# A change to a kernel

A Trainium2 kernel in raw Bass. Each change is traced through the code before it is run; then its result is given, and at the end why.

## The inputs

From the reference program:

~~~python
D_MODEL = 1024
BATCH = 1
SEQ = 512
DEPTH = 2
D_MIX = D_MODEL
DN_HEADS = 4
DN_DK = 128
DN_DV = 128
DN_CONV = 4
DN_CHUNK = 64
DN_WIDTH = DN_HEADS * DN_DV
DN_KEY_WIDTH = DN_HEADS * DN_DK
GLA_HEADS = 4
GLA_DK = 64
GLA_DV = 128
GLA_GATE_RANK = 16
GLA_TAU = 16.0
GLA_CHUNK = 16
GLA_WIDTH = GLA_HEADS * GLA_DV
GLA_KEY_WIDTH = GLA_HEADS * GLA_DK
IN_SIZES = (DN_KEY_WIDTH, DN_KEY_WIDTH, DN_WIDTH,
            DN_WIDTH,
            DN_HEADS, DN_HEADS,
            GLA_KEY_WIDTH, GLA_KEY_WIDTH, GLA_WIDTH,
            GLA_WIDTH,
            GLA_GATE_RANK)
D_IN_PROJ = 3 * 512 + 512 + 4 + 4 + 256 + 256 + 512 + 512 + 16
DEEPNORM_ALPHA = (2.0 * DEPTH) ** 0.25
DEEPNORM_BETA = (8.0 * DEPTH) ** -0.25
NORM_EPS = 1e-6
N_MIXERS = 3
BLOCK = 128
EPS = 1e-6
NEG = -1e30
SB_HEADS = 16
SB_HEAD_DIM = 64
DIL_GROUPS = ((128, 1), (512, 4), (2048, 16))
DIL_HEADS = 8
DIL_HEAD_DIM = 64
N_BUCKETS = 32
BUCKET_MAX_DIST = 2048
MLA_HEADS = 16
MLA_Q_RANK = 384
def setup_inputs(seed=0):
    out = dict(first_inputs(seed))
    for name, value in second_inputs(seed + 1).items():
        if name != "x":
            out[name + "_2"] = value
    return out
def setup_inputs(seed=0):
    import zlib
    import numpy as np
    out = dict(_drawn_inputs(seed))
    spreads = {}
    factors = {'gla_gate_b': 3.691, 'dn_norm_g': 7.785, 'gla_norm_g': 8.0}
    for name, (base, spread) in spreads.items():
        noise = np.random.default_rng([zlib.crc32(name.encode()), seed]).standard_normal(out[name].shape)
        drawn = base * np.exp(spread * noise) if base else spread * noise
        out[name] = __import__('jax').numpy.asarray(drawn.astype(out[name].dtype))
    for name, factor in factors.items():
        out[name] = (out[name] * factor).astype(out[name].dtype)
    return out
~~~

## The kernel

This version passes the check below. Parts that the changes do not touch are left out, as marked.

~~~python
import math
from collections import Counter, namedtuple
from contextlib import ExitStack, contextmanager
import numpy as np
import concourse.bass as bass
from concourse import mybir
F32 = mybir.dt.float32
F32R = mybir.dt.float32r
I32 = mybir.dt.int32
ALU = mybir.AluOpType
ACT = mybir.ActivationFunctionType
AX_X = mybir.AxisListType.X
P = 128
T = 512
D = 1024
KD = D // P
TT = T // P
LAYERS = 2
CHUNK = 2048
# ... lines 20 to 26 left out
OUT_CHUNKS = 4
HYBRID_CHUNKS = PROJ_CHUNKS + OUT_CHUNKS
SB_HEADS = 16
SB_CHUNKS = 12
DIL_HEADS = 8
# ... lines 32 to 54 left out
ROW_TILE = 32
ROW_TILES = P // ROW_TILE
# ... lines 57 to 64 left out
K_IDENT, K_ONES, K_NEGTRI, K_NEGONES, K_SPREAD = [P * n for n in range(5)]
# ... lines 66 to 107 left out
def sbuf(nc, name, shape, dtype):
    NAMES[name] += 1
    return nc.sbuf_tensor(f"{name}_{NAMES[name]}", shape, dtype)
@contextmanager
def phase(nc, *names, landed=()):
    stack = ExitStack()
    NAMES["phase"] += 1
    sems = {n: stack.enter_context(nc.semaphore(f"{n}_{NAMES['phase']}")) for n in names}
    for s in USED:
        nc.sync.sem_clear(s)
    for held in HELD:
        held.close()
    yield named(**sems)
    HELD[:] = [stack]
    USED[:] = [*sems.values(), *landed]
# ... lines 123 to 132 left out
def groups(eng, first, end, total, body):
    if first == 0:
        body(0)
        first = 1
# ... lines 137 to 147 left out
class Stream:
    def __init__(self, k, weights, base, chunks, cols, pieces, inputs, source, ahead, ready=0):
        self.ahead, self.next_landed = ahead, k.next_landed
        self.ready = ready
        self.raw, self.whi, self.wlo = k.raw, k.whi, k.wlo
        self.landed = k.landed
        self.weights, self.base, self.chunks, self.cols = weights, base, chunks, cols
# ... lines 155 to 158 left out
    def load(self, sp, s, between=None):
# ... lines 160 to 175 left out
        if self.ahead is not None:
            weights, index, cols = self.ahead
# ... lines 178 to 180 left out
    def input_high(self, act, s, first=0, end=None):
# ... lines 182 to 188 left out
    def input_low(self, dve, s, first=0, end=None):
# ... lines 190 to 193 left out
    def low(self, dve, s, c, u):
        dve.wait_ge(s.high, c + 1 - self.ready)
        dve.tensor_tensor(self.wlo[:, u, 0:self.cols], self.raw[:, u, 0:self.cols],
                          self.whi[:, u, 0:self.cols].bitcast(F32), ALU.subtract).then_inc(s.split, 1)
# ... lines 198 to 224 left out
    def feature_tile(self, pe, out, u, block0, blocks, k0, start, stop, split=None):
# ... lines 226 to 252 left out
    def products(self, pe, s, i, ps, freed=None, per_tile=1):
# ... lines 254 to 262 left out
    def token_products(self, pe, s, i, ps, tokens=None):
# ... lines 264 to 279 left out
def hybrid_projections(nc, k, layer, h, gla):
    ps, par, con, x = k.ps, h.par, k.con, k.x
# ... lines 282 to 287 left out
    with operands(nc, k, KD), ExitStack() as stack, phase(
# ... lines 289 to 320 left out
        with nc.Block() as block:
# ... lines 322 to 335 left out
            def _(pe):
                def pair(j):
# ... lines 338 to 348 left out
                    for hd in range(HEADS):
                        rows = slice(64 * (hd % 2), 64 * (hd % 2) + 64)
# ... lines 351 to 389 left out
                def small_rows(tiles):
                    for j in tiles:
                        if layer == 0 and j % (KD // 2) == 0:
                            pe.wait_ge(k.x_landed[j // (KD // 2)], 16)
                        part = slice(ROW_TILE * (j % ROW_TILES), ROW_TILE * (j % ROW_TILES + 1))
# ... lines 395 to 760 left out
def delta_gates(nc, k, h, a):
    ps, par, con = k.ps, h.par, k.con
    ident, incl = con[:, K_IDENT:K_IDENT + P], k.hcon[:, H_INCL:H_INCL + P]
    q, kk, v = h.qkv[:, 0:4], h.qkv[:, 4:8], h.qkv[:, 8:12]
    with ExitStack() as stack, phase(
# ... lines 766 to 774 left out
        with nc.Block() as block:
# ... lines 776 to 821 left out
            def _(pool):
                for n in range(HEADS):
                    pool.wait_ge(s.decay, n + 1)
                    pool.affine_select(out=decay[:, :, n], in_=decay[:, :, n], compare_op=ALU.is_ge, fill=0.0, base=0,
                                       pattern=[[0, TT], [1, P]], channel_multiplier=-1).then_inc(s.masked, 1)
# ... lines 827 to 878 left out
def solve(nc, k, layer, h, a):
    ps, con = k.ps, k.con
# ... lines 881 to 886 left out
    with ExitStack() as stack, phase(
# ... lines 888 to 904 left out
        with nc.Block() as block:
# ... lines 906 to 983 left out
            def _(dve):
                def first(t):
# ... lines 986 to 989 left out
                def update(n, t):
                    dve.wait_ge(s.both, 4 * (n - 1) + t + 1)
                    if n == last:
                        xu, new = xt[0:half, t, :, half:], both_bank(t, 1)[0:half, :, half:]
                    elif n == mid:
                        lo, hi = halves(0)
                        xl = x[hi, t, :, lo]
                        dve.tensor_tensor(xl, xl, both_bank(t, 0)[hi, :, lo], ALU.subtract).then_inc(s.inv, 1)
# ... lines 998 to 1000 left out
                        xu, new = xt[lo, t, :, hi], both_bank(t, 1)[lo, :, hi]
                    else:
                        xl = lower(x[:, t], n)
                        dve.tensor_tensor(xl, xl, lower(both_bank(t, 0), n), ALU.subtract).then_inc(s.inv, 1)
                        xu, new = upper(xt[:, t], n), upper(both_bank(t, 1), n)
                    dve.tensor_tensor(xu, xu, new, ALU.subtract).then_inc(s.inv_t, 1)
# ... lines 1007 to 1020 left out
def scans(nc, k, h, a, gla, squares):
    ps = k.ps
    with ExitStack() as stack, phase(nc, "zero", "carried", "rest", "solved", "values", "out", "out_copy", "added", "state",
# ... lines 1024 to 1026 left out
        end = TT - 1
        def bank(n):
            return ps[:, n].rearrange("p (h i) -> p h i", h=HEADS)
        with nc.Block() as block:
            @block.tensor
            def _(pe):
# ... lines 1033 to 1047 left out
                for t in range(TT):
# ... lines 1049 to 1074 left out
                    if t >= 1:
                        pe.wait_ge(s.out_copy, t)
# ... lines 1077 to 1083 left out
            def _(dve):
                dve.memset(gst[:], 0.0).then_inc(s.zero, 1)
                for t in range(TT):
                    if t:
                        dve.wait_ge(s.carried, t)
                        dve.tensor_tensor(z[:], a.vb[:, t], bank(0), ALU.subtract).then_inc(s.rest, 1)
                    if t == end:
                        break
                    old, new = states[t % 2], states[(t + 1) % 2]
                    dve.wait_ge(s.added, t + 1)
                    if t == 0:
                        dve.tensor_copy(new[:], bank(2)).then_inc(s.state, 1)
                    else:
                        dve.wait_ge(s.out, t)
                        for hd in range(HEADS):
                            dve.scalar_tensor_tensor(new[:, hd], old[:, hd], a.elast[:, hd, t:t + 1], bank(2)[:, hd],
                                                     ALU.mult, ALU.add).then_inc(s.state, 1)
                    dve.wait_ge(s.gla_added, t + 1)
                    if t == 0:
                        dve.wait_ge(s.zero, 1)
                        for y in range(2):
                            rows = slice(64 * y, 64 * y + 64)
                            dve.tensor_copy(gst.rearrange("p (f y) i -> p y f i", y=2)[rows, y],
                                            bank(4).rearrange("p (f y) i -> p y f i", y=2)[rows, y]).then_inc(s.gla_state, 1)
                        continue
                    dve.wait_ge(s.gla_out, t + 1)
                    for hd in range(HEADS):
                        rows = slice(64 * (hd % 2), 64 * (hd % 2) + 64)
# ... lines 1112 to 1115 left out
            def _(act):
                for t in range(TT):
# ... lines 1118 to 1122 left out
                    act.copy(h.qkv[:, 0:HEADS, t * P:(t + 1) * P], bank(3)).then_inc(s.out_copy, 1)
# ... lines 1124 to 1134 left out
def norms_and_output(nc, k, layer, h, squares):
    ps, con, par, x = k.ps, k.con, h.par, k.x
# ... lines 1137 to 1139 left out
    with operands(nc, k, KD), ExitStack() as stack, phase(
# ... lines 1141 to 1143 left out
        before = stack.enter_context(sbuf(nc, "residual_back", [P, KD, T], F32))
# ... lines 1145 to 1149 left out
        with nc.Block() as block:
# ... lines 1151 to 1188 left out
            def _(act):
                def inverse(j):
# ... lines 1191 to 1195 left out
                    act.activation(inv[:, j % 4], inv[:, j % 4], ACT.Exp, scale=-0.5).then_inc(s.inv_norm, 1)
# ... lines 1197 to 1220 left out
                act.activation(k.norm[:, 1], rest, ACT.Exp, scale=-0.5).then_inc(s.deviation, 1)
            @block.gpsimd
            def _(pool):
# ... lines 1224 to 1227 left out
                pool.tensor_tensor(some, x[:, 0], x[:, 1], ALU.add).then_inc(s.first_sum, 1)
# ... lines 1229 to 1241 left out
            def _(dve):
# ... lines 1243 to 1256 left out
                for tile in range(early):
                    dve.wait_ge(s.made, tile + 1)
                    dve.scalar_tensor_tensor(x[:, tile], before[:, tile], ALPHA, ps[:, tile],
                                             ALU.mult, ALU.add).then_inc(s.freed, 1)
# ... lines 1261 to 1264 left out
                def centred(tile):
                    if tile < early:
                        dve.tensor_tensor(x[:, tile], x[:, tile], middle, ALU.subtract).then_inc(s.centred, 1)
# ... lines 1268 to 1270 left out
                    dve.tensor_tensor(x[:, tile], before[:, tile], ps[:, tile], ALU.add).then_inc(s.centred, 1)
                def left_over(tile):
                    dve.tensor_tensor(x[:, tile], x[:, tile], k.norm[:, 0], ALU.subtract).then_inc(s.left_over, 1)
# ... lines 1274 to 1291 left out
                dve.scalar_tensor_tensor(rest, ps[:, 2], 1.0 / D, some, ALU.mult, ALU.subtract).then_inc(s.variance, 1)
# ... lines 1293 to 1299 left out
def add_squares(eng, s, sq, total, tiles=KD):
    for tile in range(1, tiles):
# ... lines 1302 to 1304 left out
        eng.tensor_tensor(total[:], total[:] if tile > 1 else sq[:, 0], sq[:, tile % 3], ALU.add).then_inc(s.added, 1)
def total_of_squares(pe, k, s, ready):
    ones = k.con[:, K_ONES:K_ONES + P]
# ... lines 1308 to 1311 left out
def inverse_root(act, k, ready, log_done, done, out=None):
    act.wait_ge(ready, 1)
    act.activation(k.norm[:, 0], k.ps[:, 7], ACT.Ln, bias=k.con[:, K_EPS:K_EPS + 1], scale=1.0 / D).then_inc(log_done, 1)
    act.wait_ge(log_done, 1)
    act.activation(k.norm[:, 0] if out is None else out, k.norm[:, 0], ACT.Exp, scale=-0.5).then_inc(done, 1)
def output_product(nc, k, weights, base, source, out, ahead):
    ps = k.ps
    chunks, per, banks = OUT_CHUNKS, 2, 4
    with operands(nc, k, KD), ExitStack() as stack, phase(
            nc, *GEMM, "square", "added", "out_sum", "inv_ln", "inv_out", "next_high", "next_low", landed=k.landed) as s:
        sq = stack.enter_context(sbuf(nc, "squares", [P, 3, T], F32))
        st = Stream(k, weights, base, chunks, CHUNK, per, KD, source, ahead)
        with nc.Block() as block:
# ... lines 1325 to 1328 left out
            def _(act):
                st.high(act, s, 0, 0)
                st.input_high(act, s)
                for c in range(1, chunks + 2):
                    if c < chunks:
                        st.high(act, s, c, c % 2)
                    elif c == chunks:
                        st.next_high(act, s)
                    if c >= 2:
                        for tile in range(per * (c - 2), per * (c - 1)):
# ... lines 1339 to 1348 left out
            def _(dve):
                st.low(dve, s, 0, 0)
                st.input_low(dve, s)
                for c in range(chunks):
# ... lines 1353 to 1356 left out
                    for n in range(per):
                        tile = per * c + n
# ... lines 1359 to 1364 left out
            def _(pe):
                st.wake(pe)
                for c in range(chunks):
                    pe.wait_ge(s.split, c + 1)
                    for n in range(per):
                        tile = per * c + n
# ... lines 1371 to 1375 left out
def hybrid_layer(nc, k, layer):
    with ExitStack() as stack:
        def sb(name, shape):
            return stack.enter_context(sbuf(nc, name, shape, F32))
# ... lines 1380 to 1384 left out
        with ExitStack() as inner:
            def sb2(name, shape):
                return inner.enter_context(sbuf(nc, name, shape, F32))
# ... lines 1388 to 1400 left out
def t5_buckets(dist):
    exact = N_BUCKETS // 2
    d = np.maximum(dist, 1).astype(np.float32)
    large = exact + (np.log(d / np.float32(exact)) / np.float32(math.log(BUCKET_MAX_DIST / exact))
                     * np.float32(N_BUCKETS - exact)).astype(np.int32)
    return np.where(dist < exact, dist, np.minimum(large, N_BUCKETS - 1))
def bucket_onehots():
    out = np.zeros((N_BUCKETS + 1, DIL_GROUPS, 384), np.float32)
    for g, rate in enumerate(DIL_RATES):
# ... lines 1410 to 1416 left out
def rms_norm(nc, k, m, gain, store):
    ps, x = k.ps, k.x
    ident = k.con[:, K_IDENT:K_IDENT + P]
    by_pool, by_tensor, by_vector = (0, 2, 4, 5), (1, 3, 6), (7,)
    with phase(nc, "scaled", "scaled_in_bank", "summed", "done", "done_act", "done_pool", "stored") as s:
        with nc.Block() as block:
            @block.sync
            def _(sp):
                for tiles, done in ((by_pool, s.done_pool), (by_vector, s.done)):
                    for n, j in enumerate(tiles):
# ... lines 1427 to 1430 left out
            def _(pe):
                for n, j in enumerate(by_tensor):
                    pe.matmul(ps[:, n], ident, x[:, j], start=True, stop=False)
                for n, j in enumerate(by_tensor):
# ... lines 1435 to 1437 left out
            def _(act):
                for n, j in enumerate(by_tensor):
# ... lines 1440 to 1444 left out
            def _(dve):
                for j in range(KD):
                    g = k.second[:, C_GAIN + gain * KD + j:C_GAIN + gain * KD + j + 1]
                    if j in by_vector:
# ... lines 1449 to 1451 left out
                        dve.tensor_tensor(x[:, j], x[:, j], ps[:, 4], ALU.add).then_inc(s.done, 1)
# ... lines 1453 to 1455 left out
            def _(pool):
                for j in by_pool:
                    pool.wait_ge(s.scaled, j + 1)
                    pool.tensor_tensor(x[:, j], x[:, j], m[:, j], ALU.add).then_inc(s.done_pool, 1)
def stick_projections(nc, k, squares, qk, v):
    ps, con, x = k.ps, k.con, k.x
    ones, eps, ident = con[:, K_ONES:K_ONES + P], con[:, K_EPS:K_EPS + 1], con[:, K_IDENT:K_IDENT + P]
# ... lines 1463 to 1467 left out
    with operands(nc, k, KD), ExitStack() as stack, phase(
            nc, *GEMM, "v_freed", "left_over", "scaled_x", "new_x", "square", "added", "x_sum", "inv_ln", "inv_norm", "turned", "column", landed=k.landed) as s:
        inv = stack.enter_context(sbuf(nc, "inverse_rms", [P, T], F32))
        col = stack.enter_context(sbuf(nc, "inverse_columns", [P, TT], F32))
# ... lines 1472 to 1474 left out
        with nc.Block() as block:
# ... lines 1476 to 1479 left out
            def _(pe):
                def freed(tile):
# ... lines 1482 to 1484 left out
                    elif last >= 0:
# ... lines 1486 to 1522 left out
            def _(act):
# ... lines 1524 to 1537 left out
                act.activation(inv[:], inv[:], ACT.Exp, scale=-0.5).then_inc(s.inv_norm, 1)
# ... lines 1539 to 1551 left out
            def _(dve):
                def evacuate(tile):
                    dve.wait_ge(s.made, tile + 1)
                    if tile < KD:
                        dve.scalar_tensor_tensor(qk[:, tile], bank(tile), 64 ** -0.5, inv[:], ALU.mult, ALU.mult) \
                            .then_inc(s.freed, 1)
                    else:
                        dve.tensor_tensor(qk[:, tile], bank(tile), inv[:], ALU.mult).then_inc(s.freed, 1)
                def in_low(j):
                    dve.wait_ge(s.new_x, j + 1)
                    dve.wait_ge(s.in_hi, j + 1)
                    dve.scalar_tensor_tensor(k.alo[:, j], x[:, j], gain(j), k.ahi[:, j].bitcast(F32), ALU.mult,
                                             ALU.subtract).then_inc(s.in_lo, 1)
                for j in range(KD):
                    if j >= 3:
                        dve.wait_ge(s.left_over, j - 2)
                    dve.tensor_tensor(x[:, j], x[:, j], k.norm[:, 1], ALU.mult).then_inc(s.scaled_x, 1)
                    if j + 3 < KD:
                        dve.tensor_tensor(x[:, j + 3], x[:, j + 3], k.norm[:, 0], ALU.subtract).then_inc(s.left_over, 1)
                    if j >= 1:
                        in_low(j - 1)
                    if j == 2:
                        st.low(dve, s, 1, 1)
                in_low(KD - 1)
                st.low(dve, s, 2, 0)
                dve.wait_ge(s.inv_norm, 1)
                for c in range(first_v):
                    if c >= 2:
                        st.low(dve, s, c + 1, (c + 1) % 2)
                    evacuate(2 * c)
                    evacuate(2 * c + 1)
                    if c == 4:
                        dve.wait_ge(s.turned, 1)
                        dve.tensor_copy(col[:], ps[:, 6].rearrange("p (t i) -> p t i", t=TT)[:, :, 0]).then_inc(s.column, 1)
                for c in range(first_v + 1, SB_CHUNKS):
                    st.low(dve, s, c, c % 2)
            @block.gpsimd
            def _(pool):
                for j in range(1, KD):
                    pool.wait_ge(s.square, j + 1)
                    if j > 1:
                        pool.wait_ge(s.added, j - 1)
                    pool.tensor_tensor(k.total[:], k.total[:] if j > 1 else squares[:, 0], squares[:, j], ALU.add) \
# ... lines 1595 to 1614 stand in the diff
                for g, w in enumerate(BIAS_WIDTH):
                    rows = bass.AP(k.bias_rows.tensor, g * DIL_HEADS * 384, [[384, DIL_HEADS], [0, P], [1, w]])
                    sp.dma_start(k.bias_by_row[g], rows).then_inc(s.bias_repeated, 16)
                sp.wait_ge(s.bias_repeated, 16 * DIL_GROUPS)
# ... lines 1619 to 1658 stand in the diff
                    if u >= 1:
                        values(u - 1)
                    if u + 3 < n_units:
                        scores(u + 3)
# ... lines 1663 to 1710 stand in the diff
                    if u >= 1:
# ... lines 1712 to 1738 stand in the diff
def feed_forward(nc, k, layer, m, ahead):
    ps, con, x = k.ps, k.con, k.x
    ones, eps = con[:, K_ONES:K_ONES + P], con[:, K_EPS:K_EPS + 1]
    taps = k.second[:, C_FTAP:C_FTAP + 2 * 3 * 2 * KF].rearrange("p (l w y c) -> p l w y c", l=2, w=3, y=2)
    bias = k.second[:, C_FBIAS:C_FBIAS + 2 * 2 * KF].rearrange("p (l y c) -> p l y c", l=2, y=2)
    half_chunks = DOWN_BLOCKS + KD
    chunks = 2 * half_chunks
    down_cols = DOWN_BLOCKS * P
    banks = 6
    catch_up = 5
    def is_up(c):
        return c % half_chunks < DOWN_BLOCKS
    def tiles_before(c):
        return sum(2 if is_up(m) else 1 for m in range(c))
    def gain(which, j):
        at = C_GAIN + (4 * layer + which) * KD + j
        return k.second[:, at:at + 1]
    with operands(nc, k, KD), ExitStack() as stack, phase(
            nc, "split", "high", "made", "freed", "in_hi", "in_lo", "x_sum", "x_ln", "inv_x", "scaled",
            "new_x", "x_square", "x_added", "first_half", "tap", "conv", "silu", "product", "h_hi", "h_lo", "square", "added",
            "out_sum", "inv_ln", "inv_out", "next_high", "next_low",
            landed=k.landed) as s:
        def sb(name, shape, dtype=F32):
            return stack.enter_context(sbuf(nc, name, shape, dtype))
        ahi, alo, raw, whi, wlo = k.ahi, k.alo, k.raw, k.whi, k.wlo
        hhi, hlo = sb("hidden_high", [P, DOWN_BLOCKS, T], F32R), sb("hidden_low", [P, DOWN_BLOCKS, T], F32R)
        up = sb("up_scaled", [P, 2, 2, T])
        y = sb("conv", [P, 2, 2, T])
        sq = up.rearrange("p a y t -> p (a y) t")
        inv_x = sb("inverse_rms", [P, T])
        def x_square(j):
            return (up if j < 4 else y)[:, j // 2 % 2, j % 2]
        def load(sp, c):
            if c > 2:
                sp.wait_ge(s.split, c - 2)
            if c >= chunks:
                weights, index, cols = ahead
                sp.dma_start(raw[:, c % 2, 0:cols], weights[index + c - chunks]).then_inc(k.next_landed[c % 2], 16)
            elif is_up(c):
# ... lines 1778 to 1782 left out
        def high(act, c):
            if c >= chunks:
                return
            if c == 1:
                act.wait_ge(k.landed[1], 16)
                act.copy(whi[:, 1, HALF:], raw[:, 1, HALF:]).then_inc(s.high, 1)
# ... lines 1789 to 1793 left out
            act.copy(whi[:, c % 2, 0:cols], raw[:, c % 2, 0:cols]).then_inc(s.high, 1)
        def low(dve, c):
            if c >= chunks:
                return
            if c == 1:
                dve.wait_ge(s.high, 1)
                dve.tensor_tensor(wlo[:, 1, HALF:], raw[:, 1, HALF:], whi[:, 1, HALF:].bitcast(F32),
                                  ALU.subtract).then_inc(s.split, 1)
                return
            cols = CHUNK if is_up(c) else down_cols
            dve.wait_ge(s.high, c)
            dve.tensor_tensor(wlo[:, c % 2, 0:cols], raw[:, c % 2, 0:cols], whi[:, c % 2, 0:cols].bitcast(F32),
                              ALU.subtract).then_inc(s.split, 1)
        def products(pe, q, c, block, hi, lo, start, stop):
            u = c % 2
            out = ps[:, q % banks]
            wh, wl = whi[:, u, block * P:(block + 1) * P], wlo[:, u, block * P:(block + 1) * P]
# ... lines 1811 to 1813 left out
        with nc.Block() as block:
# ... lines 1815 to 1819 left out
            def _(pe):
# ... lines 1821 to 1824 left out
                def down_block(c, b):
# ... lines 1826 to 1828 left out
                    elif c == chunks - 1 and b == KD - 1:
                        mm.then_inc(s.first_half, 1)
                for _ in range(WAKE):
                    pe.matmul(ps[:, 6], ones, con[:, 0:T], start=True, stop=True)
# ... lines 1833 to 1839 left out
                for c in range(2, chunks):
# ... lines 1841 to 1852 left out
                    elif at >= DOWN_BLOCKS + 2:
# ... lines 1854 to 1856 left out
                    elif at == DOWN_BLOCKS:
# ... lines 1858 to 1871 left out
            def _(act):
# ... lines 1873 to 1883 left out
                act.activation(inv_x[:], inv_x[:], ACT.Exp, scale=-0.5).then_inc(s.inv_x, 1)
# ... lines 1885 to 1890 left out
                for c in range(chunks):
                    half, at = c // half_chunks, c % half_chunks
                    q = tiles_before(c)
                    if is_up(c):
# ... lines 1895 to 1906 left out
                        elif c >= 5:
# ... lines 1908 to 1910 left out
                    else:
                        j = at - DOWN_BLOCKS
                        high(act, c + 2)
                        if c == chunks - 1 and ahead is not None:
                            act.wait_ge(k.next_landed[0], 16)
                            act.wait_ge(s.made, tiles_before(c))
                            act.copy(whi[:, 0], raw[:, 0]).then_inc(s.next_high, 1)
                            act.wait_ge(k.next_landed[1], 16)
                            act.wait_ge(s.first_half, 1)
                            act.copy(whi[:, 1, 0:HALF], raw[:, 1, 0:HALF]).then_inc(s.next_high, 1)
                        elif c == chunks - 1:
# ... lines 1922 to 1932 left out
            def _(pool):
                pool.wait_ge(s.split, 1)
                for j in range(1, KD):
# ... lines 1936 to 1938 left out
                    pool.tensor_tensor(k.total[:], k.total[:] if j > 1 else x_square(0), x_square(j), ALU.add) \
# ... lines 1940 to 1943 left out
            def _(dve):
                def in_low(j):
                    dve.wait_ge(s.in_hi, j + 1)
                    dve.scalar_tensor_tensor(alo[:, j], x[:, j], gain(2, j), ahi[:, j].bitcast(F32), ALU.mult,
                                             ALU.subtract).then_inc(s.in_lo, 1)
                for j in range(KD):
# ... lines 1950 to 1954 left out
                    dve.tensor_tensor(x[:, j], x[:, j], m[:, j], ALU.add).then_inc(s.new_x, 1)
# ... lines 1956 to 1965 left out
                def conv(n, yy):
                    dve.wait_ge(s.tap, 2 * n + yy + 1)
                    for back in (1, 2):
                        if back == 2:
                            dve.wait_ge(s.conv, 4 * n + 2 * yy + 1)
                        dve.scalar_tensor_tensor(y[:, n % 2, yy, back:], up[:, n % 2, yy, 0:T - back],
                                                 taps[:, layer, 2 - back, yy, n:n + 1], y[:, n % 2, yy, back:],
                                                 ALU.mult, ALU.add).then_inc(s.conv, 1)
                def h_low(n):
                    dve.wait_ge(s.h_hi, n + 1)
                    dve.tensor_tensor(hlo[:, n % DOWN_BLOCKS], y[:, n % 2, 0], hhi[:, n % DOWN_BLOCKS].bitcast(F32),
                                      ALU.subtract).then_inc(s.h_lo, 1)
                for c in range(chunks):
                    half, at = c // half_chunks, c % half_chunks
                    q = tiles_before(c)
                    if is_up(c):
# ... lines 1982 to 1989 left out
                        elif c >= 6:
# ... lines 1991 to 2004 left out
                    else:
                        j = at - DOWN_BLOCKS
                        low(dve, c + 1)
                        if c == chunks - 1 and ahead is not None:
                            dve.wait_ge(s.next_high, 1)
                            dve.tensor_tensor(wlo[:, 0], raw[:, 0], whi[:, 0].bitcast(F32), ALU.subtract) \
# ... lines 2011 to 2014 left out
                        else:
                            dve.tensor_tensor(m[:, j], m[:, j], ps[:, q % banks], ALU.add).then_inc(s.freed, 1)
                if ahead is not None:
                    dve.wait_ge(s.next_high, 2)
                    dve.tensor_tensor(wlo[:, 1, 0:HALF], raw[:, 1, 0:HALF], whi[:, 1, 0:HALF].bitcast(F32), ALU.subtract) \
# ... lines 2020 to 2022 left out
EARLY_UNITS = 2
# ... lines 2024 to 2026 left out
def unit_scores(pe, out, q, kk, unit):
    g, t, h0, heads, keys = unit
    for hd in range(h0, h0 + heads):
        rows = slice(64 * (hd % 2), 64 * (hd % 2) + 64)
        at = (hd - h0) // 2 * keys * P
        f = 4 * g + hd // 2
        mm = pe.matmul(out[:, hd % 2, at:at + keys * P], q[rows, f, t * P:(t + 1) * P],
                       kk[rows, f, (t + 1 - keys) * P:(t + 1) * P], start=True, stop=True)
# ... lines 2035 to 2046 left out
    return act.activation(x, x, ACT.Exp, bias=top[:, TT * g + t, hd:hd + 1], accum_out=total[:, TT * g + t, hd:hd + 1])
def dilated_projections(nc, k, m, inv, squares, q, kk, v, tables, sc, top, total):
    ps, con, x = k.ps, k.con, k.x
# ... lines 2050 to 2060 left out
    with operands(nc, k, KD), ExitStack() as stack, phase(
            nc, *GEMM, "v_freed", "x_sum", "inv_ln", "inv_x", "scaled", "new_x", "square", "added",
            "turned", "column", "table", "scores", "half", "biased", "exp", landed=k.landed) as s:
        units = dilated_units()[:EARLY_UNITS]
# ... lines 2065 to 2068 left out
        with nc.Block() as block:
            @block.sync
            def _(sp):
                for c in range(2, DIL_CHUNKS + 2):
# ... lines 2073 to 2079 left out
                    if c == 6:
                        sp.wait_ge(s.new_x, KD)
                        for g, w in enumerate(BIAS_WIDTH):
                            width = 2 * P if g == 0 else P
# ... lines 2084 to 2087 left out
            def _(pe):
# ... lines 2089 to 2118 left out
                for g in range(DIL_GROUPS):
                    for u in range(2):
                        st.split(pe, s, first_v + 2 * g + u)
                        if g == DIL_GROUPS - 1:
# ... lines 2123 to 2126 left out
                            unit_scores(pe, ps[:, 6:8], q, kk, units[u]).then_inc(s.scores, 1)
# ... lines 2128 to 2135 left out
            def _(act):
# ... lines 2137 to 2147 left out
                act.activation(inv, inv, ACT.Exp, scale=-0.5).then_inc(s.inv_x, 1)
# ... lines 2149 to 2151 left out
                for g in range(DIL_GROUPS):
                    st.high(act, s, first_v + 2 * g + 1, 1)
                    if g == DIL_GROUPS - 1:
                        for n, unit in enumerate(units):
                            act.wait_ge(s.biased, n + 1)
                            for hd in range(unit[2], unit[2] + unit[3]):
                                unit_exp(act, sc[:, n], top, total, unit, hd).then_inc(s.exp, 1)
# ... lines 2159 to 2166 left out
            def _(dve):
                def in_low(j):
                    dve.wait_ge(s.in_hi, j + 1)
                    dve.scalar_tensor_tensor(k.alo[:, j], x[:, j], gain(4, j), k.ahi[:, j].bitcast(F32), ALU.mult,
                                             ALU.subtract).then_inc(s.in_lo, 1)
# ... lines 2172 to 2181 left out
                for j in range(KD):
# ... lines 2183 to 2187 left out
                    dve.tensor_tensor(x[:, j], x[:, j], m[:, j], ALU.add).then_inc(s.new_x, 1)
# ... lines 2189 to 2206 left out
                for n, unit in enumerate(units):
# ... lines 2208 to 2210 left out
                    for y in range(2):
                        dve.tensor_tensor(dst[:, y], ps[:, 6 + y].rearrange("p (h w) -> p h w", h=heads // 2), tab[:, y],
                                          ALU.add).then_inc(s.half, 1)
# ... lines 2214 to 2225 left out
def group_weights(k):
    flat = k.norm[:].rearrange("p a t -> p (a t)")
    n = TT * DIL_HEADS
    def part(at, groups):
        return flat[:, at * n:(at + groups) * n].rearrange("p (g t h) -> p g t h", g=groups, t=TT)
    return named(first=flat[:, 0:2 * n].rearrange("p (t y h) -> p t y h", t=TT, y=2), low=part(2, 1)[:, 0], den=part(3, 1)[:, 0],
                 e=part(4, DIL_GROUPS), prod=part(4 + DIL_GROUPS, DIL_GROUPS), w0=part(4 + 2 * DIL_GROUPS, 1)[:, 0])
def dilated_scores(nc, k, q, kk, v, tables, num, stats, early, top, total):
    ps, con = k.ps, k.con
    ident = con[:, K_IDENT:K_IDENT + P]
    units = dilated_units()
    n_units = len(units)
    tiles = [n for n, (g, t, h0, heads, _) in enumerate(units) if h0 + heads == DIL_HEADS]
    with ExitStack() as stack, phase(
            nc, "scores", "half", "biased", "exp", "turned", "turned_read", "out", "out_copy", "classed", "step", "group_exp") as s:
        w = group_weights(k)
        first, low, den, e, prod = w.first, w.low, w.den, w.e, w.prod
# ... lines 2243 to 2254 left out
        with nc.Block() as block:
            @block.tensor
            def _(pe):
                def scores(n):
# ... lines 2259 to 2261 left out
                    unit_scores(pe, ps[:, b:b + 2], q, kk, units[n]).then_inc(s.scores, 1)
                def turn(n):
                    if n >= EARLY_UNITS:
                        pe.wait_ge(s.exp, exps(n + 1))
# ... lines 2266 to 2272 left out
                def values(n):
# ... lines 2274 to 2276 left out
                    if tile_of(n) >= 2:
                        pe.wait_ge(s.out_copy, tile_of(n) - 1)
# ... lines 2279 to 2299 left out
            def _(dve):
                def bias(n):
# ... lines 2302 to 2306 left out
                    for y in range(2):
                        dve.tensor_tensor(dst[:, y], ps[:, b + y].rearrange("p (h w) -> p h w", h=heads // 2), tab[:, y],
                                          ALU.add).then_inc(s.half, 1)
# ... lines 2310 to 2334 left out
                dve.wait_ge(s.exp, exps(n_units))
# ... lines 2336 to 2343 left out
            def _(act):
# ... lines 2345 to 2348 left out
                def copy_out(n):
                    g, t = units[n][0:2]
                    act.wait_ge(s.out, n + 1)
                    act.copy(num[:, TT * g + t], ps[:, 6 + tile_of(n) % 2]).then_inc(s.out_copy, 1)
# ... lines 2353 to 2360 left out
def dilated_output(nc, k, num, out, ahead):
    ps, con = k.ps, k.con
# ... lines 2363 to 2366 left out
    with operands(nc, k, TT), ExitStack() as stack, phase(
# ... lines 2368 to 2378 left out
        with nc.Block() as block:
# ... lines 2380 to 2383 left out
            def _(pe):
                for t in range(TT):
                    rows = slice(32 * t, 32 * t + 32)
# ... lines 2387 to 2390 left out
                for m, n in enumerate(order):
                    g, t = n // TT, n % TT
                    pe.wait_ge(s.scaled, m + 1)
                    for f in range(TT):
                        dst = ps[:, f, t * P:(t + 1) * P] if g == 0 else by_class(ps[:, f], rate)[:, t]
                        mm = pe.matmul(dst, num[:, n, f * P:(f + 1) * P], ident, start=m == 0, stop=m == len(order) - 1,
                                       skip_group_check=True)
# ... lines 2398 to 2452 left out
def second_block(nc, k, out_t):
    def sb(name, shape, where):
        return where.enter_context(sbuf(nc, name, shape, F32))
    with ExitStack() as both:
        num = sb("numerators", [P, DIL_GROUPS * TT, T], both)
        m, k.total, k.last_square = num[:, 0:KD], num[:, KD], num[:, KD + 1]
        with ExitStack() as mixer:
            o = sb("stick_out", [P, KD, T], mixer)
            with ExitStack() as inner:
                v = sb("stick_v", [P, TT, D], inner)
                qk = sb("stick_qk", [P, 2 * KD, T], inner)
# ... lines 2464 to 2482 left out
def start(nc, k, x_t, w_stream, layer_params, gate_w2, second_params, rel_bias, bucket_onehot, consts):
# ... lines 2484 to 2486 left out
    k.bias_rows = nc.dram_tensor("bias_rows", (DIL_GROUPS, DIL_HEADS, 384), F32, kind="Internal").ap()
    with ExitStack() as stack, phase(nc, "biases", "ones", "rows", "copied") as s:
        rb = stack.enter_context(sbuf(nc, "bias_by_bucket", [N_BUCKETS + 1, DIL_GROUPS * DIL_HEADS], F32))
        onehot = stack.enter_context(sbuf(nc, "bucket_onehot", [N_BUCKETS + 1, DIL_GROUPS, 384], F32))
        rows = k.first_rows
# ... lines 2492 to 2521 left out
def program(nc, x_t, w_stream, w_down, layer_params, gate_w2, second_params, rel_bias, bucket_onehot, consts, out_t):
# ... lines 2523 to 2525 left out
    with ExitStack() as stack:
# ... lines 2527 to 2530 left out
        k.con, k.x, k.raw = sb("constants", [P, N_SHARED]), sb("residual", [P, KD, T]), sb("weights_raw", [P, 2, CHUNK])
        k.second = sb("second_parameters", [P, N_SECOND])
        k.whi = stack.enter_context(sbuf(nc, "weights_high", [P, 2, CHUNK], F32R))
        k.wlo = stack.enter_context(sbuf(nc, "weights_low", [P, 2, CHUNK], F32R))
        k.norm = sb("mean_and_inverse", [P, 2, T])
        k.ps = stack.enter_context(nc.psum_tensor("psum", [P, 8, T], F32))
        k.landed, k.next_landed = [[stack.enter_context(nc.semaphore(f"weights_landed_{n}_{u}")) for u in range(2)]
# ... lines 2538 to 2551 left out
def feature_chunks(w):
    kt, n = w.shape[0] // P, w.shape[1]
    per = CHUNK // (kt * P)
# ... lines 2555 to 2560 left out
def paired_chunks(a, b):
    tiles = [w.reshape(KD, P, -1, P).transpose(2, 1, 0, 3) for w in (a, b)]
# ... lines 2563 to 2605 left out
~~~

## The check

Each version is built for the chip and then run in the instruction-level simulator with its race detector on. The run must end, and the outputs must be finite and agree with the reference within bounds. A version can fail by a data race, a semaphore race, a deadlock, NaN or inf, wrong values, a read of memory that it has not written, or a refusal by the build. The simulator fills memory that was never written with NaN and refuses most reads of bytes that still belong to an earlier tile.

## Change 1, to the kernel above

~~~diff
--- before.py
+++ after.py
@@ -1595,20 +1595,27 @@
                         .then_inc(s.added, 1)
 def stick_attention(nc, k, qk, v, out):
     ps, con = k.ps, k.con
-    negtri, negones = con[:, K_NEGTRI:K_NEGTRI + P], con[:, K_NEGONES:K_NEGONES + P]
-    pairs = SB_HEADS // 2
-    units = [(p, jt) for p in range(pairs) for jt in reversed(range(TT))]
+    pairs, per = SB_HEADS // 2, 3
+    units = [(p, n) for p in range(pairs) for n in range(per)]
     n_units = len(units)
-    with ExitStack() as stack, phase(nc, "z", "capped", "exp", "log", "softplus", "masked", "later", "sums", "weights",
-                                     "kept", "out", "out_copy", "bias_repeated") as s:
+    width = (3 * P, 3 * P, 4 * P)
+    blocks = (((3, 0, P), (2, P, 3 * P)), ((1, 0, 3 * P),), ((0, 0, 4 * P),))
+    earlier = (((0, 0, P, 2 * P),),
+               ((0, P, 3 * P, P), (0, 0, P, 2 * P)),
+               ((1, 0, 3 * P, P), (0, P, 3 * P, 2 * P), (0, 0, P, 3 * P)))
+    with ExitStack() as stack, phase(nc, "z", "capped", "exp", "log", "softplus", "masked", "high", "low", "sums", "weights",
+                                     "kept", "out", "out_copy", "signs", "bias_repeated") as s:
         zc = stack.enter_context(sbuf(nc, "z_capped", [P, 3, 2, T], F32))
         softp = stack.enter_context(sbuf(nc, "softplus", [P, 2, 2, T], F32))
-        later = stack.enter_context(sbuf(nc, "later_keys", [P, 2, 2, T], F32))
         w = stack.enter_context(sbuf(nc, "weights", [P, 2, 2, T], F32))
+        signs = stack.enter_context(sbuf(nc, "minus_ones", [P, 2 * P], F32R))
+        negtri, negones = signs[:, 0:P], signs[:, P:2 * P]
+        parts = [x.rearrange("p u c -> p (u c)") for x in (k.whi, k.wlo)]
         def zbank(u):
             return ps[:, 2 * (u % 3):2 * (u % 3) + 2]
-        def made_later(u):
-            return (TT - 1) * (u // TT) + min(u % TT, TT - 1)
+        def part(x, p, n):
+            first = 2 * 3 * P * (2 * n + p % 2 if n < 2 else 4)
+            return x[:, first:first + 2 * width[n]].rearrange("p (y i) -> p y i", y=2)
         with nc.Block() as block:
             @block.sync
             def _(sp):
@@ -1619,40 +1626,47 @@
             @block.tensor
             def _(pe):
                 def scores(u):
-                    p, jt = units[u]
+                    p, n = units[u]
                     if u >= 3:
                         pe.wait_ge(s.weights, u - 2)
-                    for y in range(2):
-                        rows = slice(64 * y, 64 * y + 64)
-                        mm = pe.matmul(zbank(u)[:, y, jt * P:], qk[rows, 8 + p, jt * P:(jt + 1) * P],
-                                       qk[rows, p, jt * P:], start=True, stop=False, skip_group_check=True)
+                    for m, (jt, first, end) in enumerate(blocks[n]):
+                        for y in range(2):
+                            rows = slice(64 * y, 64 * y + 64)
+                            mm = pe.matmul(zbank(u)[:, y, first:end], qk[rows, 8 + p, jt * P:(jt + 1) * P],
+                                           qk[rows, p, jt * P:], start=m == 0, stop=False, skip_group_check=True)
                     mm.then_inc(s.z, 1)
                 def sums(u):
-                    p, jt = units[u]
-                    pe.wait_ge(s.softplus, u + 1)
-                    pe.wait_ge(s.masked, u + 1)
-                    if jt < TT - 1:
-                        pe.wait_ge(s.later, 2 * made_later(u))
+                    p, n = units[u]
+                    if n == 0:
+                        pe.wait_ge(s.low, u + 1)
+                    for of, first, end, to in earlier[n]:
+                        for y in range(2):
+                            for x in parts:
+                                pe.matmul(zbank(u)[:, y, to:to + end - first], negones, part(x, p, of)[:, y, first:end],
+                                          start=False, stop=False, skip_group_check=True)
+                    if n:
+                        pe.wait_ge(s.low, u + 1)
                     for y in range(2):
-                        if jt < TT - 1:
-                            pe.matmul(zbank(u)[:, y, (jt + 1) * P:], negones, later[:, u % 2, y, (jt + 1) * P:],
-                                      start=False, stop=False, skip_group_check=True)
-                        mm = pe.matmul(zbank(u)[:, y, jt * P:], negtri, softp[:, u % 2, y, jt * P:],
+                        pe.matmul(zbank(u)[:, y, 0:width[n]], negtri, part(parts[0], p, n)[:, y],
+                                  start=False, stop=False, skip_group_check=True)
+                        mm = pe.matmul(zbank(u)[:, y, 0:width[n]], negtri, part(parts[1], p, n)[:, y],
                                        start=False, stop=True, skip_group_check=True)
                     mm.then_inc(s.sums, 1)
                 def values(u):
-                    p, jt = units[u]
+                    p, n = units[u]
                     pe.wait_ge(s.kept, u + 1)
-                    if jt == TT - 1 and p >= 2:
+                    if n == 0 and p >= 2:
                         pe.wait_ge(s.out_copy, p - 1)
-                    for y in range(2):
-                        hd = 2 * p + y
-                        mm = pe.matmul(ps[64 * y:64 * y + 64, 6 + p % 2, jt * P:], v[:, jt, hd * 64:hd * 64 + 64],
-                                       w[:, u % 2, y, jt * P:], start=jt == TT - 1, stop=jt == 0,
-                                       skip_group_check=True)
+                    for jt, first, end in blocks[n]:
+                        for y in range(2):
+                            hd = 2 * p + y
+                            mm = pe.matmul(ps[64 * y:64 * y + 64, 6 + p % 2, jt * P:], v[:, jt, hd * 64:hd * 64 + 64],
+                                           w[:, u % 2, y, first:end], start=jt == TT - 1, stop=jt == 0,
+                                           skip_group_check=True)
                     mm.then_inc(s.out, 1)
                 for u in range(3):
                     scores(u)
+                pe.wait_ge(s.signs, 1)
                 for u in range(n_units + 1):
                     if u < n_units:
                         sums(u)
@@ -1663,48 +1677,54 @@
             @block.vector
             def _(dve):
                 def cap(u):
-                    jt = units[u][1]
+                    n = units[u][1]
                     dve.wait_ge(s.z, u + 1)
                     if u >= 3:
                         dve.wait_ge(s.log, u - 2)
                         dve.wait_ge(s.softplus, u - 2)
-                    dve.tensor_scalar(zc[:, u % 3, :, jt * P:], zbank(u)[:, :, jt * P:], 40.0, None, ALU.min) \
+                    dve.tensor_scalar(zc[:, u % 3, :, 0:width[n]], zbank(u)[:, :, 0:width[n]], 40.0, None, ALU.min) \
                         .then_inc(s.capped, 1)
                 def softplus(u):
-                    jt = units[u][1]
+                    n = units[u][1]
                     dve.wait_ge(s.log, u + 1)
                     if u >= 2:
-                        dve.wait_ge(s.sums, u - 1)
-                        dve.wait_ge(s.later, 2 * made_later(u - 1))
-                    dve.tensor_tensor(softp[:, u % 2, :, jt * P:], zbank(u)[:, :, jt * P:], zc[:, u % 3, :, jt * P:],
-                                      ALU.max).then_inc(s.softplus, 1)
+                        dve.wait_ge(s.high, u - 1)
+                        dve.wait_ge(s.low, u - 1)
+                    dve.tensor_tensor(softp[:, u % 2, :, 0:width[n]], zbank(u)[:, :, 0:width[n]],
+                                      zc[:, u % 3, :, 0:width[n]], ALU.max).then_inc(s.softplus, 1)
+                def low(u):
+                    p, n = units[u]
+                    dve.wait_ge(s.high, u + 1)
+                    dve.tensor_tensor(part(parts[1], p, n), softp[:, u % 2, :, 0:width[n]],
+                                      part(parts[0], p, n).bitcast(F32), ALU.subtract).then_inc(s.low, 1)
                 def copy_out(p):
-                    dve.wait_ge(s.out, TT * (p + 1))
+                    dve.wait_ge(s.out, per * (p + 1))
                     dve.tensor_copy(out[:, p], ps[:, 6 + p % 2]).then_inc(s.out_copy, 1)
+                dve.tensor_copy(signs[:], con[:, K_NEGTRI:K_NEGTRI + 2 * P]).then_inc(s.signs, 1)
                 cap(0)
                 cap(1)
                 for u in range(n_units):
                     softplus(u)
                     if u + 2 < n_units:
                         cap(u + 2)
-                    if u >= 5 and (u - 5) % TT == 0:
-                        copy_out((u - 5) // TT)
+                    low(u)
+                    if u >= per + 1 and (u - per - 1) % per == 0:
+                        copy_out((u - per - 1) // per)
                 copy_out(pairs - 1)
             @block.scalar
             def _(act):
                 def logs(u):
-                    jt = units[u][1]
-                    z = zc[:, u % 3, :, jt * P:]
+                    z = zc[:, u % 3, :, 0:width[units[u][1]]]
                     act.wait_ge(s.capped, u + 1)
                     act.activation(z, z, ACT.Exp).then_inc(s.exp, 1)
                     act.wait_ge(s.exp, u + 1)
                     act.activation(z, z, ACT.Ln, bias=con[:, K_ONE:K_ONE + 1]).then_inc(s.log, 1)
                 def weights(u):
-                    jt = units[u][1]
+                    n = units[u][1]
                     act.wait_ge(s.sums, u + 1)
                     if u >= 2:
                         act.wait_ge(s.out, u - 1)
-                    act.activation(w[:, u % 2, :, jt * P:], zbank(u)[:, :, jt * P:], ACT.Exp).then_inc(s.weights, 1)
+                    act.activation(w[:, u % 2, :, 0:width[n]], zbank(u)[:, :, 0:width[n]], ACT.Exp).then_inc(s.weights, 1)
                 for u in range(n_units + 1):
                     if u < n_units:
                         logs(u)
@@ -1712,27 +1732,22 @@
                         weights(u - 1)
             @block.gpsimd
             def _(pool):
-                def keep(x, jt):
-                    d = x[:, :, jt * P:(jt + 1) * P]
+                def keep(x, n):
+                    tiles = len(blocks[n])
+                    d = x[:, :, 0:tiles * P].rearrange("p y (b i) -> p y b i", b=tiles)
                     return pool.affine_select(out=d, in_=d, compare_op=ALU.is_gt, fill=0.0, base=0,
-                                              pattern=[[0, 2], [1, P]], channel_multiplier=-1)
+                                              pattern=[[0, 2], [0, tiles], [1, P]], channel_multiplier=-1)
                 for u in range(n_units + 1):
                     if u < n_units:
-                        jt = units[u][1]
+                        p, n = units[u]
                         pool.wait_ge(s.softplus, u + 1)
-                        keep(softp[:, u % 2], jt).then_inc(s.masked, 1)
+                        keep(softp[:, u % 2], n).then_inc(s.masked, 1)
+                        if n < 2 and p >= 2:
+                            pool.wait_ge(s.sums, per * (p - 1))
+                        elif n == 2 and p:
+                            pool.wait_ge(s.sums, per * p)
                         pool.wait_ge(s.masked, u + 1)
-                        if u >= 1:
-                            pool.wait_ge(s.sums, u)
-                        new, old = later[:, (u + 1) % 2], later[:, u % 2]
-                        if jt == TT - 1:
-                            pool.tensor_copy(new[:, :, jt * P:], softp[:, u % 2, :, jt * P:]).then_inc(s.later, 2)
-                        elif jt > 0:
-                            pool.wait_ge(s.later, 2 * made_later(u))
-                            pool.tensor_copy(new[:, :, jt * P:(jt + 1) * P], softp[:, u % 2, :, jt * P:(jt + 1) * P]) \
-                                .then_inc(s.later, 1)
-                            pool.tensor_tensor(new[:, :, (jt + 1) * P:], old[:, :, (jt + 1) * P:],
-                                               softp[:, u % 2, :, (jt + 1) * P:], ALU.add).then_inc(s.later, 1)
+                        pool.tensor_copy(part(parts[0], p, n), softp[:, u % 2, :, 0:width[n]]).then_inc(s.high, 1)
                     if u >= 1:
                         pool.wait_ge(s.weights, u)
                         keep(w[:, (u - 1) % 2], units[u - 1][1]).then_inc(s.kept, 1)
~~~

### Trace

1. Hunks in order.
 - Setup: units become 24 triples, `(p, n)` with n in 0..2. `width` is (384, 384, 512), and `blocks` and `earlier` hold column maps. `later` goes. `signs` (F32R, [P, 256]) arrives, and `k.whi`/`k.wlo` are viewed flat as `parts`. Semaphores `high`, `low` and `signs` replace `later`.
 - PE: `scores`, `sums` and `values` are rewritten over blocks, touching banks 0-5 through `zbank(u)` and banks 6-7.
 - DVE: `cap` and `softplus` change widths and waits; a new `low(u)` and a `signs` copy appear.
 - ACT: only widths change.
 - Pool: `keep` gains a tile dimension, and one copy into `parts[0]` replaces the `later` work.

2. Space in `parts`. `first = 768 * (2n + p % 2)` gives 0 and 768 for n=0, then 1536 and 2304 for n=1. For n=2 it is 768*4 = 3072, with 2*512 = 1024 columns, ending at 4096. The flat view has 2*2048 = 4096 columns, so the slots are disjoint and in bounds.

3. Columns. For n=0, jt=3 sits at 0:128 (query tile 3) and jt=2 at 128:384 (query tiles 2 and 3). `qk[rows, p, jt * P:]` has widths 128 and 256, matching. `earlier[0]` sends columns 0:128 to 256, which is query 3 of jt=2. For n=1, unit 0's 128:384 goes to 128 and its 0:128 to 256. For n=2, the targets are 128, 256 and 384. Every target names the same query as its source, so the arithmetic is intact.

4. Does the second score block destroy the first? For m=0, `start` is true in bank y; the Trainium skill's PSUM page says this clears the bits of the whole bank. The m=1 matmul then meets clear bits at 128:384 and overwrites there. Columns 0:128 keep their data and set bits, so later `start=False` sums accumulate. Each y has its own bank, so two score row groups do not share one.

5. `keep`: the first `tiles * P` columns are exactly the diagonal query tiles (two for n=0, one otherwise). The pattern `[[0, 2], [0, tiles], [1, P]]` tests i - p > 0 in each, as the removed pattern did. `signs` copies con columns 2P:4P, namely negtri then negones, and PE waits `s.signs` before `sums(0)`.

6. Reuse of `parts[0]`. For n<2 and p>=2, Pool waits `sums >= 3(p-1)`, so pair p-2, the last user of that parity, is finished. For n=2 and p>=1 it waits `sums >= 3p`, so the previous pair is finished. DVE's `low` waits `high >= u+1`, which inherits this. The reuse of `softp` is covered by `high >= u-1` and `low >= u-1`.

7. `sums(u)` against the DVE reads of `zbank(u)`. The removed lines put `pe.wait_ge(s.softplus, u + 1)` ahead of every sums matmul. Now only n=0 waits `s.low >= u+1` first. For n>=1 the loop over `earlier[n]` issues matmuls into `zbank(u)[:, y, to:...]`, and only afterwards comes `if n: pe.wait_ge(s.low, u + 1)`. DVE reads that same `zbank(u)` twice: in `cap(u)`, and in `softplus(u)`, whose `ALU.max` takes raw z as an input. The question is whether another wait orders `softplus(u)` before those matmuls.

8. First trip, u=1 (p=0, n=1, banks 2 and 3). PE has issued scores 0, 1 and 2, waited `signs >= 1`, and in `sums(0)` waited `low >= 1`. Iteration 0 then runs `scores(3)`, which waits `weights >= 1`. Iteration 1 enters `sums(1)` and at once writes columns 128:384 and 256:384 of banks 2 and 3.
 - DVE order: cap(0), cap(1), softplus(0), cap(2), low(0), softplus(1). `low >= 1` therefore covers cap(1) but precedes softplus(1).
 - ACT order: logs(0), logs(1), weights(0). `weights >= 1` shows log(1) is complete, which lets softplus(1) start but does not show that it ran.
 - Pool: `kept` is first waited in `values(0)`, which follows `sums(1)` in iteration 1.
 No path leads from completion of softplus(1) to the matmuls of sums(1).

9. Middle trip, u=10 (p=3, n=1, banks 2 and 3). On reaching `sums(10)`, PE holds `low >= 10`, `weights >= 10` from scores(12), and `kept >= 9` from values(8). `kept` = 9 is raised in Pool's iteration 9, after `softplus >= 10`, meaning softplus(9). DVE issues softplus(10) only after low(9). The gap is the same, and it holds for n=2, for example u=11 after `low >= 11`.

10. Last trip, u=23 (n=2, banks 4 and 5). No `scores` remain in iterations 21 and 22, so the `weights` wait disappears too. PE has `low >= 23` from sums(22) and `kept >= 22` from values(21). Pool raises that 22 after softplus(22), whose count is 23. softplus(23) remains unordered, with an even shorter delay in front of the write.

11. Could timing or queue order make step 8 harmless? DVE and PE are separate queues, so no order follows from issue. The PSUM page says TensorE writing while VectorE reads one bank and quadrant raises a collision, and asks for a semaphore guard by bank. In addition, a z already reduced by the matmuls would enter the max. In a common schedule softplus(1) may finish during weights(0) and scores(3), but nothing in the code requires it.

12. Other places. `values(u)` waits `kept >= u+1`, and its `start=jt == TT - 1` holds only for the jt=3 block of n=0; the jt=2 matmul's columns lie inside that full-bank clear. `copy_out(p)` waits `out >= 3(p+1)`. It runs at u=4, 7, ..., 22 for p=0..6, then once for p=7. DVE at u=4 needs out(2), which needs PE's values(2) after sums(3), and that needs low(3), already issued; no cycle appears. The Trainium skill does not say how Pool rounds into F32R, but `low` subtracts whatever was stored.

13. Weighing. Layout, masks and slot reuse hold. The one fault is the moved wait: for every unit with n>=1, PE writes `zbank(u)` with nothing ordering it after `softplus(u)` has read that bank. It is first met at u=1. The absence of an order holds on every schedule, so the race detector should report it before any numeric difference matters. The forecast is a data race on PSUM.

Verdict before the run: it fails with a data race (chance of passing: 6 in 100).

### Result

The version failed with a data race.

~~~text
PsumBankConflict: PSUM bank conflict (core 0): PE WRITE(psum) and the earlier DVE READ(psum) both use PSUM bank 2, partitions 0-31, and nothing orders them: the earlier instruction is DVE instruction #636 and engine PE is only synchronized with DVE instructions through #635.
Prior Instruction I-8747 : DVE TensorTensor wait:S[log_13]>=2 out=[dt.float32@softplus_1_set+1024:[[2048, 128], [512, 2], [1, 384]]] in=[dt.float32@psum_set+1024:[[4096, 128], [512, 2], [1, 384]], dt.float32@z_capped_1_set+1024:[[3072, 128], [512, 2], [1, 384]]] op=AluOpType.max  update:S[softplus_13]++1
Current Instruction I-8264 :  PE Matmult out=[dt.float32@psum_set+1152:[[4096, 128], [1, 256]]] in=[dt.float32r@weights_high_1_set+128:[[4096, 128], [1, 256]], dt.float32r@minus_ones_1_set+128:[[256, 128], [1, 128]]] start_tensor_calc=False stop_tensor_calc=False tile_size=(128, 128) tile_position=(0, 0) 
~~~

## Trying a fix

Step 8 found this. The current PE instruction is a `negones` matmul of `sums(1)` at bank 2. The prior DVE instruction #636 is `softplus(1)`, and PE is ordered only through #635, `low(0)`. For `n >= 1`, `s.softplus` must be awaited before the `earlier[n]` loop.

~~~diff
--- before.py
+++ after.py
@@ -1640,4 +1640,6 @@
                     if n == 0:
                         pe.wait_ge(s.low, u + 1)
+                    else:
+                        pe.wait_ge(s.softplus, u + 1)
                     for of, first, end, to in earlier[n]:
                         for y in range(2):
~~~

Count `u + 1` of `s.softplus` follows both DVE reads of `zbank(u)`, so the early matmuls can no longer overlap them. No cycle is added: the later wait on `s.low` in the same `sums(u)` already needs `softplus(u)`. The operands of earlier units are covered by the preceding call's `low` wait. What remains is a hidden fault, chiefly wrong values from the split into `parts`, which looks less likely than a pass. Chance of passing: 87 in 100.

The patched version passed the check.

The pass confirms that `s.softplus` supplies the missing order at every unit with `n >= 1`; the patched version was not run on a chip. It cures the fault and adds no more order than needed. The matmuls over `earlier[n]` can still run ahead of `low(u)`, but no longer ahead of `softplus(u)`. The one added wait covers n of 1 and 2, and for n of 0 the `s.low` wait stands first.

## Why change 1 failed

The PSUM page of the Trainium skill gives the rule: two engines on one bank and quadrant must be kept apart by a semaphore. Before the change, `pe.wait_ge(s.softplus, u + 1)` stood ahead of all matmuls of `sums(u)` and kept them behind the DVE read.

A chip could be harmed (not run): by that page an overlap raises `PSUM_COLLISION` and can corrupt the read, and a z already reduced could enter the max.

The trace in hindsight. Steps 7 and 8 decided it: they name the unit, the bank and the missing order that the run reported. The counts in steps 9 and 10 recompute correctly, as do the slots in step 2 (0, 768, 1536, 2304, 3072 to 4096).

Step 1 is false in "24 triples": `units` holds 24 two-element tuples, 8 pairs times 3 values of n. It is also false that `cap` changes its waits: in the diff its waits on `s.z`, `s.log` and `s.softplus` stand as before, and only its columns change; of the two, only `softplus` has new waits.

The failing run settles that no unseen wait orders softplus(1) before the matmul. The pass of the patched version supports steps 3 to 6 and 12 (layout, slot reuse, no cycle) in the simulator only. How Pool rounds into F32R, left open in step 12, was not isolated by a run, though the values came out within bounds. No second fault showed.

To carry over. When a wait at the head of a PSUM accumulation is replaced by a later one so that some matmuls can start early, list every other engine that still reads or writes that bank in the same quadrants and find the wait that orders each such access before the first early matmul.
